# A change to a kernel

A Trainium2 kernel in raw Bass. Each change is traced through the code before it is run; then its result is given, and at the end why.

## The inputs

From the reference program:

~~~python
D_MODEL = 2048
BATCH = 1
SEQ = 1024
DEPTH = 1
DEC_BATCH = 1
DEC_SEQ = 32
PAST_LEN = 512
CHUNK = 64
HEAD_DIM = 64
MIX_WIDTH = D_MODEL
N_HEADS_TOTAL = MIX_WIDTH // HEAD_DIM
H_A = 3 * N_HEADS_TOTAL // 8
H_B = 3 * N_HEADS_TOTAL // 8
H_B_KV = H_B // 3
H_C = N_HEADS_TOTAL - H_A - H_B
W_A = H_A * HEAD_DIM
W_B = H_B * HEAD_DIM
KV_B = H_B_KV * HEAD_DIM
W_C = H_C * HEAD_DIM
SB_BLOCK = 128
WINDOW = 128
B_PREV_CHUNKS = WINDOW // CHUNK
C_PREV_CHUNKS = 8
C_REACH = C_PREV_CHUNKS * CHUNK
REL_CLIP = 128
NORM_EPS = 1e-6
MASK_VALUE = -1e30
SPLIT_SIZES = (W_A, W_A, W_A, W_A, W_B, KV_B, KV_B, W_B, W_C, W_C, W_C, W_C)
D_IN = sum(SPLIT_SIZES)
kernel_name = 'hybrid_streaming_sb_swa_chunkband_step'
_drawn_inputs = setup_inputs
def setup_inputs(seed: int = 0) -> dict:
    key = jax.random.key(seed)
    ks = jax.random.split(key, 14)
    lb, lc = min(WINDOW, PAST_LEN), min(C_REACH, PAST_LEN)
    f32 = jnp.float32
    return {
        'x_prompt': jax.random.normal(ks[0], (BATCH, SEQ, D_MODEL), f32),
        'x_sample': jax.random.normal(ks[1], (DEC_BATCH, DEC_SEQ, D_MODEL), f32),
        'cache_a_k': jax.random.normal(ks[2], (DEPTH, DEC_BATCH, PAST_LEN, H_A, HEAD_DIM), f32),
        'cache_a_v': jax.random.normal(ks[3], (DEPTH, DEC_BATCH, PAST_LEN, H_A, HEAD_DIM), f32),
        'cache_b_k': jax.random.normal(ks[4], (DEPTH, DEC_BATCH, lb, H_B_KV, HEAD_DIM), f32),
        'cache_b_v': jax.random.normal(ks[5], (DEPTH, DEC_BATCH, lb, H_B_KV, HEAD_DIM), f32),
        'cache_c_k': jax.random.normal(ks[6], (DEPTH, DEC_BATCH, lc, H_C, HEAD_DIM), f32),
        'cache_c_v': jax.random.normal(ks[7], (DEPTH, DEC_BATCH, lc, H_C, HEAD_DIM), f32),
        'norm_pre': 1.0 + 0.1 * jax.random.normal(ks[8], (DEPTH, D_MODEL), f32),
        'norm_post': 1.0 + 0.1 * jax.random.normal(ks[9], (DEPTH, D_MODEL), f32),
        'w_in': jax.random.normal(ks[10], (DEPTH, D_MODEL, D_IN), f32) * D_MODEL ** -0.5,
        'w_out': jax.random.normal(ks[11], (DEPTH, MIX_WIDTH, D_MODEL), f32) * MIX_WIDTH ** -0.5,
        'attn_sinks': 0.5 * jax.random.normal(ks[12], (DEPTH, H_B), f32),
        'rel_bias': 0.1 * jax.random.normal(ks[13], (DEPTH, H_C, 2 * REL_CLIP + 1), f32),
    }
def setup_inputs(seed=0):
    import zlib
    import numpy as np
    out = dict(_drawn_inputs(seed))
    spreads = {}
    factors = {'attn_sinks': 6.947, 'rel_bias': 7.318}
    for name, (base, spread) in spreads.items():
        noise = np.random.default_rng([zlib.crc32(name.encode()), seed]).standard_normal(out[name].shape)
        drawn = base * np.exp(spread * noise) if base else spread * noise
        out[name] = jnp.asarray(drawn.astype(out[name].dtype))
    for name, factor in factors.items():
        out[name] = (out[name] * factor).astype(out[name].dtype)
    return out
~~~

## The kernel

This version passes the check below. Parts that the changes do not touch are left out, as marked.

~~~python
from contextlib import ExitStack
import concourse.bass as bass
import numpy as np
from concourse import mybir
F32, F32R, BF16 = mybir.dt.float32, mybir.dt.float32r, mybir.dt.bfloat16
ALU, ACT, AX = mybir.AluOpType, mybir.ActivationFunctionType, mybir.AxisListType
P = 128
D = 2048
KT = D // P
SEQ, DEC, PAST = 1024, 32, 512
TOK = SEQ + DEC
GROUPS = 3
GN = TOK // GROUPS
DH = 64
CHUNK = 64
H_A, H_B, H_BKV, H_C = 12, 12, 4, 8
W_A, W_B, KV_B, W_C = H_A * DH, H_B * DH, H_BKV * DH, H_C * DH
NA, NB, NC = H_A // 2, H_BKV // 2, H_C // 2
REP = H_B // H_BKV
WINDOW, CLIP = 128, 128
EPS = 1e-6
# ... lines 22 to 24 left out
A_Q, A_K, A_V, A_G = 0, W_A, 2 * W_A, 3 * W_A
# ... lines 26 to 29 left out
PIECE = 512
RING = 4
TILES = 4 * NA + (2 + 2 * REP) * NB + 4 * NC
PAIRS = NA + REP * NB + NC
TT = SEQ // P
TR = 7
GATE_PARTS = 8
BQ = 4 * P
# ... lines 38 to 51 left out
def build(nc, x_prompt, x_sample, cache_a_k, cache_a_v, cache_b_k, cache_b_v, cache_c_k, cache_c_v,
          norm_pre, norm_post, w_in, w_out, attn_sinks, rel_bias, alibi,
          y_prompt, y_sample, ak_p, av_p, ak_s, av_s, bk_p, bv_p, bk_s, bv_s, ck_p, cv_p, ck_s, cv_s):
    ctx = ExitStack()
    with ctx:
        def sb(name, shape, dt=F32):
            return ctx.enter_context(nc.sbuf_tensor(name, shape, dt))
        def sem(name):
            return ctx.enter_context(nc.semaphore(name))
        act_hi_t = sb("act_hi", [P, KT * TOK + P - DEC], F32R)
        act_lo_t = sb("act_lo", [P, KT * TOK + P - DEC], F32R)
        act_hi = act_hi_t[:, 0:KT * TOK].rearrange("p (k t) -> p k t", k=KT)
        act_lo = act_lo_t[:, 0:KT * TOK].rearrange("p (k t) -> p k t", k=KT)
        w_raw = sb("w_raw", [P, RING, PIECE])
        w_hi = sb("w_hi", [P, RING, PIECE], F32R)
        w_lo = sb("w_lo", [P, RING, PIECE], F32R)
        arena = sb("arena", [P, 11616])
        at = [0]
        def cut(n):
            at[0] += n
            return arena[:, at[0] - n:at[0]]
        kT = cut(TOK + P - DEC)
        qT, gT, oT = cut(TOK), cut(TOK), cut(TOK)
        v_nat = cut(9 * P).rearrange("p (b c) -> p b c", b=9)
        kc = cut(4 * P).rearrange("p (b c) -> p b c", b=4)
        vc = cut(4 * P).rearrange("p (b c) -> p b c", b=4)
        kcT = cut(4 * P)
        work0 = at[0]
        work = cut(4608)
        k_nat = work[:, 0:9 * P].rearrange("p (b c) -> p b c", b=9)
        e_buf = [work[:, 512 * i:512 * i + 512] for i in (0, 1)]
        sp_buf = [work[:, 512 * i:512 * i + 512] for i in (2, 3)]
        r_buf = [work[:, 512 * i:512 * i + 512] for i in (4, 5)]
        wt_buf = [work[:, 512 * i:512 * i + 512] for i in (6, 7)]
# ... lines 86 to 93 stand in the diff
                 [w_raw[:, 2 * i:2 * i + 2, :].rearrange("p a b -> p (a b)") for i in (0, 1)]]
        mask_c = sb("mask_c", [P, 640])
        ident = sb("ident", [P, P])
        neg_tri = sb("neg_tri", [P, P])
        neg_ones = sb("neg_ones", [P, P])
        ident_b = sb("ident_b", [P, P], BF16)
        mask_b = sb("mask_b", [P, P], BF16)
        small = sb("small", [P, 170])
        ssq, var = small[:, 0:9], small[:, 9:18]
# ... lines 103 to 112 stand in the diff
        X = 3
        O_BANK = 7
# ... lines 115 to 121 stand in the diff
        consts = sem("consts")
        rel_in, ext_made, ext_out, toep_out = sem("rel_in"), sem("ext_made"), sem("ext_out"), sem("toep_out")
        raw_in = [sem(f"raw_in{i}") for i in range(RING)]
        hi_made, lo_made, piece_used = sem("hi_made"), sem("lo_made"), sem("piece_used")
        proj_done, proj_out = sem("proj_done"), sem("proj_out")
        tr_done, tr_out = sem("tr_done"), sem("tr_out")
        kc_in, vc_in = sem("kc_in"), sem("vc_in")
        k_stored, v_stored, cache_moved = sem("k_stored"), sem("v_stored"), sem("cache_moved")
        z_ready, e_ready, e_capped, l_ready = sem("z_ready"), sem("e_ready"), sem("e_capped"), sem("l_ready")
        sp_ready, r_ready, t_done, w_ready, pv_done = (sem(n) for n in ("sp_ready", "r_ready", "t_done", "w_ready", "pv_done"))
        gate_exp, gate_made = sem("gate_exp"), sem("gate_made")
        o_done, mix_made, mix_stored = sem("o_done"), sem("mix_made"), sem("mix_stored")
        bias_in, bias_made = sem("bias_in"), sem("bias_made")
        s_ready, s_biased, p_exp, den_made, p_normed = (sem(n) for n in ("s_ready", "s_biased", "p_exp", "den_made", "p_normed"))
        pt_done, pt_out, bpv_done = sem("pt_done"), sem("pt_out"), sem("bpv_done")
        mixed_in = [sem(f"mixed_in{i}") for i in range(4)]
        mx_hi, mx_lo = sem("mx_hi"), sem("mx_lo")
        post_in = [sem("post_in0"), sem("post_in1")]
        y_done, y_sq, y_out = sem("y_done"), sem("y_sq"), sem("y_out")
        yv_sum, yv_var, yv_std, yv_rstd = (sem(n) for n in ("yv_sum", "yv_var", "yv_std", "yv_rstd"))
        res_in = [sem("res_in0"), sem("res_in1")]
        fin_made, y_stored = sem("fin_made"), sem("y_stored")
        w_in_v = w_in[0].rearrange("(k p) c -> p k c", p=P)
        w_out_v = w_out[0].rearrange("(k p) c -> p k c", p=P)
        CONSTS = 9
        passed = {e.engine: sem(f"passed_{n}") for n, e in (("pe", nc.tensor), ("dve", nc.vector), ("pool", nc.gpsimd))}
        def a_tile(i, n):
            return 4 * i + n
        def b_tile(b, n):
            return 4 * NA + (2 + 2 * REP) * b + n
        def c_tile(c, n):
            return 4 * NA + (2 + 2 * REP) * NB + 4 * c + n
        def stored(kind, i, r=0):
            if kind == "a":
                return 16 * i + 1
            if kind == "b":
                return 16 * NA + 32 * (REP * i + r) + 1
# ... lines 159 to 167 left out
        TOKSETS = ((0, 1, 2, 3), (4, 5, 6, 7, 8))
# ... lines 169 to 178 left out
        def _(sp):
            def cols(T, base, halves=None):
                for q in range(4):
                    if not (isinstance(T, int) and T == 0):
                        sp.wait_ge(lo_made, 4 * T + q - 3)
                    dst = w_raw[:, q, :].rearrange("p (k c) -> p k c", k=4)
                    if halves is None:
                        sp.dma_start(dst, w_in_v[:, 4 * q:4 * q + 4, bass.ds(base, P)]).then_inc(raw_in[q], 16)
                    else:
                        for s, b in enumerate(halves):
                            sp.dma_start(dst[:, :, 64 * s:64 * s + 64],
                                         w_in_v[:, 4 * q:4 * q + 4, bass.ds(b, 64)]).then_inc(raw_in[q], 8 * 2)
            def caches(kind, i):
                _, pair, kv = numbers(kind, i)
                if not isinstance(i, int) or kind != "a" or i > 0:
# ... lines 194 to 196 left out
                for cache, dst, s in ((ck, kc, kc_in), (cv, vc, vc_in)):
                    src = cache[0, 0].rearrange("(b p) h d -> p b (h d)", p=P)
                    sp.dma_start(dst[:, 0:nb, :], src[:, :, bass.ds(P * i, P)]).then_inc(s, 16)
            def store(kind, i, which):
# ... lines 201 to 203 left out
                src, s = ((k_nat, k_stored), (v_nat, v_stored))[which]
# ... lines 205 to 207 left out
                sp.dma_start(prompt[0, 0].rearrange("(b p) h d -> p b (h d)", p=P)[:, :, bass.ds(P * i, P)],
                             src[:, (SEQ - keep) // P:8, :]).then_inc(s, 16)
                sp.dma_start(sample[0, 0].rearrange("t h d -> t (h d)")[total - DEC:total, bass.ds(P * i, P)],
                             src[0:DEC, 8, :]).then_inc(s, 16)
            def store_mixed(pair, rows):
                sp.wait_ge(mix_made, 3 * pair + 4)
                n = P // len(rows)
                for s, row in enumerate(rows):
                    sp.dma_start(mixed_d[bass.ds(row, n), :], oT[n * s:n * s + n, :]).then_inc(mix_stored, 16)
            def unit_a(i, nxt):
                caches("a", i)
                cols(a_tile(i, 1), A_V + P * i)
                cols(a_tile(i, 2), A_Q + P * i)
                cols(a_tile(i, 3), A_G + P * i)
                store("a", i, 0)
# ... lines 223 to 238 stand in the diff
            sp.dma_start(toep_d, bass.AP(ext_d, P - 1, [[384, H_C], [-1, P], [1, 2 * P]])).then_inc(toep_out, 16)
            sp.wait_ge(x_lo, 4 * (TT + 1))
            unit_a(0, lambda: cols(a_tile(1, 0), A_K + P))
            with sp.Fori(1, NA - 1) as i:
                unit_a(i, lambda: cols(a_tile(i + 1, 0), A_K + P * i + P))
            unit_a(NA - 1, lambda: cols(b_tile(0, 0), B_K))
            for b in range(NB):
                caches("b", b)
                cols(b_tile(b, 1), B_V + P * b)
                for r in range(REP):
                    h0 = 2 * REP * b + r
                    pair = NA + REP * b + r
                    cols(b_tile(b, 2 + 2 * r), None, [B_Q + DH * h0, B_Q + DH * (h0 + REP)])
                    if r == 1:
                        store("b", b, 1)
                    if r:
                        store_mixed(pair - 1, [W_A + DH * (h0 - 1), W_A + DH * (h0 - 1 + REP)])
                    sp.wait_ge(o_done, 3 * pair)
                    for s in (0, 1):
                        sp.dma_start(bias[:, s, 0:2 * P], alibi[h0 + REP * s]).then_inc(bias_in, 16)
                        sp.dma_start(sink_in[:, s:s + 1],
                                     attn_sinks[0, h0 + REP * s:h0 + REP * s + 1].partition_broadcast(P)).then_inc(bias_in, 16)
                    cols(b_tile(b, 3 + 2 * r), None, [B_G + DH * h0, B_G + DH * (h0 + REP)])
                    if r == 0:
                        store("b", b, 0)
                if b + 1 < NB:
                    cols(b_tile(b + 1, 0), B_K + P * (b + 1))
                else:
                    cols(c_tile(0, 0), C_K)
                store_mixed(pair, [W_A + DH * h0, W_A + DH * (h0 + REP)])
            def unit_c(c, nxt):
                caches("c", c)
                cols(c_tile(c, 1), C_V + P * c)
                cols(c_tile(c, 2), C_Q + P * c)
                for s in (0, 1):
                    sp.dma_start(bias[:, s, 3 * P:5 * P], toep_d[bass.ds(2 * c + s, 1)].rearrange("o q k -> (o q) k")).then_inc(bias_in, 16)
                cols(c_tile(c, 3), C_G + P * c)
                store("c", c, 0)
                if nxt:
                    cols(c_tile(c + 1, 0), C_K + P * c + P)
                else:
                    for k in range(RING):
                        out_piece(0, 0, k)
                store("c", c, 1)
                if not nxt:
                    sp.wait_ge(proj_done, 3 * TILES)
                    sp.wait_ge(mix_stored, MIX_ALL - 16)
                    for j in range(4):
                        mixed_load(4 * j, min(4 * j + 4, KT - 1), mixed_in[j])
                store_mixed(NA + REP * NB + c, [W_A + W_B + P * c])
            def out_piece(g, n, k):
                pc = P3 + KT * NCH * g + KT * n + k
                sp.wait_ge(lo_made, pc - 3)
                sp.dma_start(w_raw[:, k % RING, :], w_out_v[:, k, bass.ds(PIECE * n, PIECE)]).then_inc(raw_in[k % RING], 16)
# ... lines 293 to 301 left out
            def gain_chunk(g, n):
                if not (g == 0 and n < 2):
                    sp.wait_ge(y_out, out_count(NCH * g + n - 1))
                sp.dma_start(post_gain[n % 2], norm_post[0, PIECE * n:PIECE * n + PIECE].partition_broadcast(P)).then_inc(post_in[n % 2], 16)
            def residual(g, e):
# ... lines 307 to 310 left out
                if tt < TT:
                    sp.dma_start(x_res[g][half], x_prompt[0, P * tt:P * tt + P, c]).then_inc(res_in[half], 16)
                else:
                    sp.dma_start(x_res[g][half][0:DEC, :], x_sample[0, :, c]).then_inc(res_in[half], 16)
            halves = 2 * len(TOKSETS[0])
            for g in range(2):
                for n in range(NCH):
                    gain_chunk(g, n)
                    for k in range(RING, KT):
# ... lines 320 to 325 left out
                    elif g == 0:
                        for k in range(RING):
                            out_piece(1, 0, k)
                        residual(0, 0)
                        residual(0, 1)
            sp.wait_ge(lo_made, P3 + 2 * KT * NCH)
            for e in range(halves, 2 * (TT + 1)):
                residual(1, e)
        @block.tensor
        def _(pe):
            mm = nc.tensor.matmul
            def wait_for(s, value, apart):
                if apart:
# ... lines 339 to 385 stand in the diff
                    if lot == 4:
                        pe.wait_ge(tr_out, TR * kvn + g + 1)
                    if g < 2:
                        for n in range(4):
                            t = 4 * g + n
                            last = nc.tensor.transpose(bank(b, P, P, P * n), src[:, P * t:P * t + P], ident[:, :])
                    else:
                        last = nc.tensor.transpose(bank(b, P, DEC), src[:, SEQ:TOK], ident[:, :])
                    last.then_inc(tr_done, 1)
            def turn_cache(kvn, nb):
                pe.wait_ge(kc_in, 16 * (kvn + 1))
                for n in range(nb):
                    last = nc.tensor.transpose(bank(X + 3, P, P, P * n), kc[:, n, :], ident[:, :])
                last.then_inc(tr_done, 1)
            def stick_breaking(i, T, pair, kvn):
                pe.wait_ge(proj_out, 3 * (T + 2) + 6)
                pe.wait_ge(tr_out, TR * kvn + TR)
                base = NSTEP_A * i
                def scores(t):
                    zb = X + t % 4
                    if t >= 4:
                        pe.wait_ge(w_ready, base + t - 3)
                    if t < len(A_STEPS):
                        j, h, kt, c0, _ = A_STEPS[t]
                        hp = slice(DH * h, DH * h + DH)
                        last = mm(bank(zb, BQ - c0, P, c0), kT[hp, P * kt:P * kt + P], qT[hp, BQ * j + c0:BQ * j + BQ],
                                  start=True, stop=False, skip_group_check=True)
                        if kt >= 4 * j:
                            last = mm(bank(zb, P, P, c0), ident_b[:, :], mask_b[:, :], start=False, stop=False,
                                      skip_group_check=True)
                    else:
                        h = t - len(A_STEPS)
                        hp = slice(DH * h, DH * h + DH)
                        for blk in range(5):
                            keys = kcT[hp, P * blk:P * blk + P] if blk < 4 else kT[hp, SEQ:SEQ + P]
                            mm(bank(zb, DEC, P, DEC * blk), keys, qT[hp, SEQ:TOK], start=(blk == 0), stop=False,
                               skip_group_check=True)
                        last = mm(bank(zb, DEC, P, DEC * 4), ident_b[:, :], mask_b[:, 0:DEC],
                                  start=False, stop=False, skip_group_check=True)
                    last.then_inc(z_ready, 1)
                def suffix(t):
# ... lines 427 to 429 left out
                    if t < len(A_STEPS):
                        j, h, kt, c0, pos = A_STEPS[t]
                        last = mm(bank(zb, BQ - c0, P, c0), neg_tri[:, :], sp_t[:, c0:BQ], start=False, stop=(pos == 0),
                                  skip_group_check=True)
                        if pos:
                            pe.wait_ge(r_ready, R_BEFORE[-1] * i + R_BEFORE[t])
                            c1 = A_STEPS[t - 1][3]
                            last = mm(bank(zb, BQ - c1, P, c1), neg_ones[:, :], r_buf[pos % 2][:, c1:BQ],
                                      start=False, stop=True, skip_group_check=True)
                    else:
                        mm(bank(zb, 5 * DEC), neg_tri[:, :], sp_t[:, 0:5 * DEC], start=False, stop=False,
                           skip_group_check=True)
                        for blk in range(1, 5):
                            later = sp_t[:, DEC * blk:DEC * blk + DEC].unsqueeze(1).broadcast_to([P, blk, DEC])
                            last = mm(bank(zb, DEC * blk), neg_ones[:, :], later, start=False, stop=(blk == 4),
                                      skip_group_check=True)
                    last.then_inc(t_done, 1)
                def values(t):
# ... lines 448 to 451 left out
                    if t < len(A_STEPS):
                        j, h, kt, c0, pos = A_STEPS[t]
                        hp = slice(DH * h, DH * h + DH)
                        last = mm(ps[hp, 512 * O_BANK + c0:512 * O_BANK + BQ], v_nat[:, kt, hp], wt[:, c0:BQ],
                                  start=(pos == 0), stop=(kt == 0), skip_group_check=True)
                    else:
                        h = t - len(A_STEPS)
                        hp = slice(DH * h, DH * h + DH)
                        for blk in range(5):
                            rows = P if blk < 4 else DEC
                            v = vc[:, blk, hp] if blk < 4 else v_nat[0:DEC, 8, hp]
                            last = mm(ps[hp, 512 * O_BANK:512 * O_BANK + DEC], v, wt[0:rows, DEC * blk:DEC * blk + DEC],
                                      start=(blk == 0), stop=(blk == 4), skip_group_check=True)
                    last.then_inc(o_done if t in ENDS_A else pv_done, 1)
                pe.wait_ge(vc_in, 16 * (kvn + 1))
                pe.wait_ge(proj_out, 3 * (T + 3) + 6)
# ... lines 468 to 474 left out
            def band(n, nb, T, pair, kvn):
                pe.wait_ge(proj_out, 3 * T + 6)
                pe.wait_ge(tr_out, TR * kvn + TR)
                pe.wait_ge(vc_in, 16 * (kvn + 1))
                pe.wait_ge(proj_out, 3 * T + 9)
# ... lines 480 to 483 left out
                def scores(t):
# ... lines 485 to 489 left out
                    if m < TT:
                        nk = keys_of(m)
                        k0 = P * (m + 1) - nk
                        for c in range(0, nk, 512):
                            w = min(512, nk - c)
                            last = mm(bank(sb_, w, P, c), qT[hp, P * m:P * m + P], kT[hp, k0 + c:k0 + c + w],
                                      start=True, stop=True, skip_group_check=True)
                    else:
                        mm(bank(sb_, nc_keys, DEC), qT[hp, SEQ:TOK], kcT[hp, 0:nc_keys], start=True, stop=True,
                           skip_group_check=True)
                        last = mm(bank(sb_, DEC, DEC, nc_keys), qT[hp, SEQ:TOK], kT[hp, SEQ:TOK],
                                  start=(nc_keys == 512), stop=True, skip_group_check=True)
                    last.then_inc(s_ready, 1)
                def turn_p(t):
# ... lines 504 to 508 left out
                    if m < TT:
                        for c in range(keys_of(m) // P):
                            last = nc.tensor.transpose(bank(0, P, P, P * c), s[:, P * c:P * c + P], ident[:, :])
                    else:
                        for c in range(nc_keys // P):
                            nc.tensor.transpose(bank(0, DEC, P, DEC * c), s[0:DEC, P * c:P * c + P], ident[0:DEC, 0:DEC])
                        c = nc_keys // P
                        last = nc.tensor.transpose(bank(0, DEC, DEC, DEC * c), s[0:DEC, nc_keys:nc_keys + DEC],
                                                   ident[0:DEC, 0:DEC])
                    last.then_inc(pt_done, 1)
                def values(t):
# ... lines 520 to 525 left out
                    if m < TT:
                        nk = keys_of(m) // P
                        out = ps[hp, 512 * O_BANK + P * (m % 4):512 * O_BANK + P * (m % 4) + P]
                        for c in range(nk):
                            last = mm(out, v_nat[:, m + 1 - nk + c, hp], pT[:, P * c:P * c + P],
                                      start=(c == 0), stop=(c == nk - 1), skip_group_check=True)
                    else:
                        out = ps[hp, 512 * O_BANK:512 * O_BANK + DEC]
                        for c in range(nc_keys // P):
                            mm(out, vc[:, c, hp], pT[:, DEC * c:DEC * c + DEC], start=(c == 0), stop=False,
                               skip_group_check=True)
                        c = nc_keys // P
                        last = mm(out, v_nat[0:DEC, 8, hp], pT[0:DEC, DEC * c:DEC * c + DEC], start=False, stop=True,
                                  skip_group_check=True)
                    last.then_inc(o_done if t in ENDS_B else bpv_done, 1)
                pe.wait_ge(proj_out, 3 * T + 9)
                for t in range(NSTEP_B + 3):
                    if t < NSTEP_B:
                        scores(t)
                    if 0 <= t - 2 < NSTEP_B:
                        turn_p(t - 2)
# ... lines 547 to 553 stand in the diff
                turn_cache(kvn, 1 if kind == "b" else 4)
                project(T + 2)
                pe.wait_ge(proj_out, 3 * (T + 1) + 6)
                turn_rows(oT, kvn, 4)
                project(T + 3)
            with pe.Fori(0, NA) as i:
# ... lines 560 to 565 stand in the diff
                for r in range(REP):
                    if r:
# ... lines 568 to 577 stand in the diff
                ends = LAST_PIECES if last_chunk else END_PIECES
                by_piece = [(k, j) for k in range(KT - ends) for j in range(len(toks))]
                by_tile = [(k, j) for j in range(len(toks)) for k in range(KT - ends, KT)]
                for k, j in by_piece + by_tile:
                    if j == 0:
                        if first:
                            pe.wait_ge(mx_lo, k + 1)
                        pe.wait_ge(lo_made, P3 + KT * (NCH * g + n) + k + 1)
                    if k == 0 and not first:
                        before = (0, NCH * len(TOKSETS[0]))[g] + len(toks) * n + j - len(toks) + 1
                        if g == 1 and isinstance(n, int) and n == 0:
                            before = min(j + 1, len(TOKSETS[0])) + (NCH - 1) * len(TOKSETS[0])
                        pe.wait_ge(y_out, before)
                    th = act_hi_t[:, TOK * k + P * toks[j]:TOK * k + P * toks[j] + P]
                    tl = act_lo_t[:, TOK * k + P * toks[j]:TOK * k + P * toks[j] + P]
                    mm(bank(j), th, w_hi[:, k % RING, :], start=(k == 0), stop=False)
                    mm(bank(j), th, w_lo[:, k % RING, :], start=False, stop=False)
                    last = mm(bank(j), tl, w_hi[:, k % RING, :], start=False, stop=(k == KT - 1))
                    if k == KT - 1:
                        last.then_inc(y_done, 1)
                    elif j == len(toks) - 1:
                        last.then_inc(piece_used, 1)
            out_chunk(0, 0, True)
            with pe.Fori(1, NCH) as n:
                out_chunk(0, n, False)
            out_chunk(1, 0, False)
            with pe.Fori(1, NCH - 1) as n:
                out_chunk(1, n, False)
            out_chunk(1, NCH - 1, False, True)
# ... lines 607 to 638 stand in the diff
                    if q < 3:
                        act.wait_ge(piece_used, 3 * T + q + 1)
                    else:
                        act.wait_ge(proj_done, 3 * T + 3)
                    fn(w_hi[:, q, :], w_raw[:, q, :], ACT.Copy).then_inc(hi_made, 1)
            def rows_out(dst, kvn, lot):
                for g in range(3):
                    act.wait_ge(tr_done, TR * kvn + lot + g + 1)
                    if g < 2:
                        fn(dst[:, 4 * g:4 * g + 4, :], bank(X + g).rearrange("p (b c) -> p b c", b=4),
                           ACT.Copy).then_inc(tr_out, 1)
                    else:
                        fn(dst[0:DEC, 8, :], bank(X + g, P, DEC), ACT.Copy).then_inc(tr_out, 1)
            def keys_out(kind, kvn):
# ... lines 653 to 655 left out
                act.wait_ge(tr_done, TR * kvn + 4)
                fn(kcT[:, 0:P * nb], bank(X + 3, P * nb), ACT.Copy).then_inc(tr_out, 1)
# ... lines 658 to 660 left out
            def gate(T, pair, kvn, st):
                act.wait_ge(proj_out, 3 * T + 6)
                act.wait_ge(tr_done, TR * kvn + TR)
                act.wait_ge(mix_stored, st)
                fn(oT[:, :], gT[:, :], ACT.Exp, scale=-1.0).then_inc(gate_exp, 1)
# ... lines 666 to 670 left out
            def stick_breaking(i, pair, kvn):
# ... lines 672 to 675 left out
                for t in range(NSTEP_A + 2):
                    if t < NSTEP_A:
# ... lines 678 to 681 left out
                        fn(e_buf[t % 2][:, a:b], bank(X + t % 4, b - a, P, a), ACT.Exp).then_inc(e_ready, 1)
                    u = t - 1
                    if 0 <= u < NSTEP_A:
                        a, b = span(u)
                        act.wait_ge(e_capped, base + u + 1)
                        fn(e_buf[u % 2][:, a:b], e_buf[u % 2][:, a:b], ACT.Ln, bias=1.0).then_inc(l_ready, 1)
                    u = t - 2
                    if u >= 0:
# ... lines 690 to 693 left out
                        fn(wt_buf[u % 2][:, a:b], bank(X + u % 4, b - a, P, a), ACT.Exp).then_inc(w_ready, 1)
            def band(n, nb, pair):
                base = NSTEP_B * n
                ncb = 1 if nb == 2 else 4
                for t in range(NSTEP_B + 2):
                    if t < NSTEP_B:
# ... lines 700 to 704 left out
                        fn(s, s, ACT.Exp, bias=neg_max[0:rows, t:t + 1], scale=-1.0,
                           accum_out=row_sum[0:rows, t:t + 1]).then_inc(p_exp, 1)
                    u = t - 2
                    if u >= 0:
# ... lines 709 to 712 left out
                        if m < TT:
                            nk = P * min(m + 1, nb)
                            fn(pT_buf[u % 2][:, 0:nk], bank(0, nk), ACT.Copy).then_inc(pt_out, 1)
                        else:
                            c = DEC * ncb
                            fn(pT_buf[u % 2][:, 0:c], bank(0, c), ACT.Copy)
                            fn(pT_buf[u % 2][0:DEC, c:c + DEC], bank(0, DEC, DEC, c), ACT.Copy).then_inc(pt_out, 1)
# ... lines 720 to 763 left out
            def mixed_hi(k):
                act.wait_ge(mixed_in[k // 4], 16 if k < KT - 1 else 32)
                fn(act_hi[:, k, :], act_lo[:, k, :].bitcast(F32), ACT.Copy).then_inc(mx_hi, 1)
            for k in range(4):
                mixed_hi(k)
            def std_of(tt):
                rows = P if tt < TT else DEC
                act.wait_ge(yv_var, tt + 1)
                fn(std_y[0:rows, tt:tt + 1], var_y[0:rows, tt:tt + 1], ACT.Sqrt).then_inc(yv_std, 1)
            def squares(g, n, j):
                rows = P if TOKSETS[g][j] < TT else DEC
                act.wait_ge(y_done, out_count(NCH * g + n) + j + 1)
                fn(y[0:rows, j, PIECE * n:PIECE * n + PIECE], bank(j, 512, rows), ACT.Square,
                   accum_out=ssq_y[0:rows, 4 * TOKSETS[g][j] + n:4 * TOKSETS[g][j] + n + 1]).then_inc(y_sq, 1)
            def next_hi(g, n, k):
                act.wait_ge(raw_in[k % RING], R3 + 16 * (4 * (NCH * g + n) + k // 4) + 32)
                if k < KT - 1:
                    act.wait_ge(piece_used, 3 * TILES + (KT - 1) * (NCH * g + n) + k + 1)
                else:
                    act.wait_ge(y_done, out_count(NCH * g + n + 1))
                fn(w_hi[:, k % RING, :], w_raw[:, k % RING, :], ACT.Copy).then_inc(hi_made, 1)
            for g in (0, 1):
                for n in range(NCH):
# ... lines 787 to 806 left out
                    for k in range(KT - END_PIECES, KT):
# ... lines 808 to 810 left out
        def _(dve):
            v = nc.vector
            for g in range(GROUPS):
                v.memset(small[:, 150 + g:151 + g], 0.0).then_inc(proj_out, 1)
            v.memset(small[:, 155:156], 0.0).then_inc(mix_made, 1)
            v.memset(kT[:, TOK:TOK + P - DEC], 0.0)
            v.memset(act_hi_t[:, KT * TOK:].bitcast(F32), 0.0)
            v.memset(act_lo_t[:, KT * TOK:].bitcast(F32), 0.0)
            dve.wait_ge(rel_in, 16)
            v.tensor_copy(ext[:, 0:P], tab[:, 2 * CLIP:2 * CLIP + 1].broadcast_to([H_C, P])).then_inc(ext_made, 1)
            v.tensor_copy(ext[:, P:P + 2 * CLIP], tab[:, 2 * CLIP - 1::-1]).then_inc(ext_made, 1)
            dve.wait_ge(gain_in, 16)
            def refined_rstd(r, var_, s, n):
                t = newton[0:r.shape[0], :]
                v.reciprocal(r, r).then_inc(s, 1)
                dve.wait_ge(s, 4 * n + 1)
                v.scalar_tensor_tensor(t, r, var_, r, ALU.mult, ALU.mult).then_inc(s, 1)
                dve.wait_ge(s, 4 * n + 2)
                v.tensor_scalar(t, t, -0.5, 1.5, ALU.mult, ALU.add).then_inc(s, 1)
# ... lines 830 to 866 stand in the diff
                        for g in range(GROUPS):
                            dve.wait_ge(proj_done, 3 * T + g + 1)
                            d = dst[:, GN * g:GN * g + GN]
                            if scale is None:
                                v.tensor_copy(d, bank(g, GN)).then_inc(proj_out, 1)
                            else:
                                v.tensor_scalar(d, bank(g, GN), scale, None, ALU.mult).then_inc(proj_out, 1)
                    low(4 * T + 4 + q, q)
            def make_gate(pair, c):
                part = slice(TOK // GATE_PARTS * c, TOK // GATE_PARTS * (c + 1))
                made = 3 * GATE_PARTS * pair + 3 * c
                dve.wait_ge(gate_exp, pair + 1)
                v.tensor_scalar(oT[:, part], oT[:, part], 1.0, None, ALU.add).then_inc(gate_made, 1)
                dve.wait_ge(gate_made, made + 1)
                v.reciprocal(oT[:, part], oT[:, part]).then_inc(gate_made, 1)
                dve.wait_ge(gate_made, made + 2)
                v.tensor_tensor(gT[:, part], gT[:, part], oT[:, part], ALU.mult).then_inc(gate_made, 1)
            def mix(pair, n):
# ... lines 885 to 887 left out
                v.tensor_tensor(oT[:, a:b], bank(O_BANK, b - a), gT[:, a:b], ALU.mult).then_inc(mix_made, 1)
# ... lines 889 to 912 left out
            def band(n, nb, pair):
                base = NSTEP_B * n
                ncb = 1 if nb == 2 else 4
                for t in range(NSTEP_B + 1):
                    if t == 11:
                        mix(pair, 0)
                    if t < NSTEP_B:
# ... lines 920 to 930 left out
                        v.tensor_tensor_reduce(out=s_buf[t % 3][0:rows, 0:nk], in0=bank(X + 2 * (t % 2), nk, rows),
                                               in1=bias[0:rows, h, a:a + nk], scale=-1.0,
                                               scalar=neg_sink[0:rows, h:h + 1] if nb == 2 else -NEG,
                                               op0=ALU.add, op1=ALU.min, accum_out=neg_max[0:rows, t:t + 1]).then_inc(s_biased, 1)
# ... lines 935 to 937 left out
                    if u >= 0:
# ... lines 939 to 946 left out
                        v.tensor_scalar(s, s, r, None, ALU.mult).then_inc(p_normed, 1)
# ... lines 948 to 957 left out
            with dve.Fori(0, NB) as b:
# ... lines 959 to 962 left out
                for r in range(REP):
                    tile(T + 2 + 2 * r, qT, SCALE)
                    tile(T + 3 + 2 * r, gT)
                    dve.wait_ge(bias_in, 64 * (REP * b + r + 1))
                    v.tensor_scalar(neg_sink[:, :], sink_in[:, :], -1.0, None, ALU.mult).then_inc(bias_made, 1)
# ... lines 968 to 970 left out
            with dve.Fori(0, NC) as c:
# ... lines 972 to 977 left out
                dve.wait_ge(bias_in, 64 * REP * NB + 32 * c + 32)
                for h in (0, 1):
                    v.tensor_scalar(bias[:, h, 0:3 * P], mask_c[:, 0:3 * P], bias[:, h, 3 * P:3 * P + 1], None, ALU.add)
                    last = v.tensor_tensor(bias[:, h, 4 * P:5 * P], bias[:, h, 4 * P:5 * P], mask_c[:, 4 * P:5 * P], ALU.add)
                last.then_inc(bias_made, 1)
# ... lines 983 to 992 left out
            def with_gain(g, n, j):
# ... lines 994 to 996 left out
                v.tensor_tensor(y[0:rows, j, PIECE * n:PIECE * n + PIECE], bank(j, 512, rows),
                                post_gain[n % 2][0:rows, :], ALU.mult).then_inc(y_out, 1)
# ... lines 999 to 1134 left out
~~~

## The check

Each version is built for the chip and then run in the instruction-level simulator with its race detector on. The run must end, and the outputs must be finite and agree with the reference within bounds. A version can fail by a data race, a semaphore race, a deadlock, NaN or inf, wrong values, a read of memory that it has not written, or a refusal by the build. The simulator fills memory that was never written with NaN and refuses most reads of bytes that still belong to an earlier tile. The race detector takes semaphore waits and drains, with what follows from them, as order. Queue order serves between TensorE's matmuls and transposes, except in the row-tile case below; on another engine it does not order a compute instruction's write after an earlier compute instruction's read, whatever the distance. It also counts as data races, when nothing orders them, two engines on one PSUM bank and 32-partition quadrant, reads included; two matmuls from different row tiles of one tiling mode into one bank and quadrant; and two Pool instructions in which different Q7 cores both read or both write the same 16 partitions, the cores being counted from each operand's start partition. A wait on an engine's compute instruction covers its earlier compute instructions. Most reads of SBUF or PSUM bytes last written under another tensor's name are refused, padding included.

## Change 1, to the kernel above

~~~diff
--- before.py
+++ after.py
@@ -86,8 +86,9 @@
         s_buf = [work[:, 640 * i:640 * i + 640] for i in (0, 1, 2)]
         pT_buf = [work[:, 640 * i:640 * i + 640] for i in (3, 4)]
         bias = work[:, 3200:4480].rearrange("p (h c) -> p h c", h=2)
-        x_t = [arena[:, 1152 + D * i:1152 + D * i + D] for i in (0, 1)]
-        pre_gain = arena[:, 1152 + 2 * D:1152 + 3 * D]
+        x_t = [arena[:, 1152 + D * i:1152 + D * i + D] for i in range(3)]
+        pre_gain = arena[:, 1152 + 3 * D:1152 + 4 * D]
+        squares_x = arena[:, 1152 + 4 * D:1152 + 4 * D + D // 2].bitcast(BF16)
         y = arena[:, 0:5 * D].rearrange("p (t c) -> p t c", t=5)
         post_gain = [arena[:, 5 * D + 512 * i:5 * D + 512 * i + 512] for i in (0, 1)]
         x_res = [[arena[:, 4 * D + 1024 * i:4 * D + 1024 * i + 1024] for i in (0, 1)],
@@ -103,10 +104,10 @@
         neg_max, row_sum, rden = (small[:, 20 + 18 * i:38 + 18 * i] for i in range(3))
         sink_in, neg_sink = small[:, 92:94], small[:, 94:96]
         ssq_y = small[:, 96:132]
-        std_x, std_y, newton = small[:, 141:143], small[:, 160:169], small[:, 144:145]
+        std_x, std_y, newton = small[:, 141:144], small[:, 160:169], small[:, 144:145]
         var_y = small[:, 132:141]
-        tab = work[0:H_C, 2048:2048 + 2 * CLIP + 1]
-        ext = work[0:H_C, 2560:2560 + 384]
+        tab = arena[0:H_C, 10400:10400 + 2 * CLIP + 1]
+        ext = arena[0:H_C, 10400 + 2 * P + 8:10400 + 2 * P + 8 + 384]
         ps = ctx.enter_context(nc.psum_tensor("ps", [P, 8 * 512], F32))
         def bank(b, n=512, r=P, c=0):
             return ps[0:r, 512 * b + c:512 * b + c + n]
@@ -115,7 +116,7 @@
         mixed_d = nc.dram_tensor("mixed_scratch", (D, TOK), F32, kind="Internal").ap()
         ext_d = nc.dram_tensor("rel_ext", (H_C, 384), F32, kind="Internal")
         toep_d = nc.dram_tensor("rel_toeplitz", (H_C, P, 2 * P), F32, kind="Internal").ap()
-        x_in = [sem("x_in0"), sem("x_in1")]
+        x_in = [sem(f"x_in{i}") for i in range(3)]
         gain_in = sem("gain_in")
         x_sq, x_var, x_std, x_rstd, x_norm = (sem(n) for n in ("x_sq", "x_var", "x_std", "x_rstd", "x_norm"))
         xt_done, x_hi, x_lo = sem("xt_done"), sem("x_hi"), sem("x_lo")
@@ -223,16 +224,17 @@
                 nxt()
                 store("a", i, 1)
                 store_mixed(i, [P * i])
-            sp.dma_start(x_t[0], x_prompt[0, 0:P, :]).then_inc(x_in[0], 16)
-            sp.dma_start(x_t[1], x_prompt[0, P:2 * P, :]).then_inc(x_in[1], 16)
-            sp.dma_start(pre_gain, norm_pre[0].partition_broadcast(P)).then_inc(gain_in, 16)
-            cols(0, A_K)
-            with sp.Fori(0, TT // 2 - 1) as i:
-                for s in (0, 1):
-                    sp.wait_ge(xt_done, 4 * (2 * i + s) + 4)
-                    sp.dma_start(x_t[s], x_prompt[0, bass.ds(P * (2 * i + 2 + s), P), :]).then_inc(x_in[s], 16)
-            sp.wait_ge(xt_done, 4 * (TT - 2) + 4)
-            sp.dma_start(x_t[0][0:DEC, :], x_sample[0]).then_inc(x_in[0], 16)
+            for t in range(TT + 1):
+                if t >= 3:
+                    sp.wait_ge(xt_done, 4 * (t - 3) + 4)
+                if t < TT:
+                    sp.dma_start(x_t[t % 3], x_prompt[0, P * t:P * t + P, :]).then_inc(x_in[t % 3], 16)
+                else:
+                    sp.dma_start(x_t[t % 3][0:DEC, :], x_sample[0]).then_inc(x_in[t % 3], 16)
+                if t == 0:
+                    sp.dma_start(pre_gain, norm_pre[0].partition_broadcast(P)).then_inc(gain_in, 16)
+                if t == 2:
+                    cols(0, A_K)
             sp.wait_ge(ext_made, 2)
             sp.dma_start(ext_d.ap(), ext).then_inc(ext_out, 16)
             sp.wait_ge(ext_out, 16)
@@ -339,47 +341,53 @@
                     wait_apart(pe, s, value)
                 else:
                     pe.wait_ge(s, value)
-            def x_tile(t, s, rows):
+            def x_tile(t):
+                rows = P if t < TT else DEC
                 for g in range(4):
-                    b = (0, 1, 2, 7)[g]
                     pe.wait_ge(x_norm, t + 1)
-                    if not (isinstance(t, int) and t == 0):
+                    if t:
                         pe.wait_ge(x_lo, 4 * t + g - 3)
                     for c in range(4):
-                        last = nc.tensor.transpose(ps[:, 512 * b + rows * c:512 * b + rows * c + rows],
-                                                   x_t[s][0:rows, P * (4 * g + c):P * (4 * g + c) + P],
+                        last = nc.tensor.transpose(bank(X + g, rows, P, rows * c),
+                                                   x_t[t % 3][0:rows, P * (4 * g + c):P * (4 * g + c) + P],
                                                    ident[0:rows, 0:rows])
                     last.then_inc(xt_done, 1)
-            pe.wait_ge(consts, CONSTS)
-            x_tile(0, 0, P)
-            x_tile(1, 1, P)
-            with pe.Fori(1, TT // 2) as i:
-                x_tile(2 * i, 0, P)
-                x_tile(2 * i + 1, 1, P)
-            x_tile(TT, 0, DEC)
-            pe.wait_ge(x_lo, 4 * (TT + 1))
+            def product(g, q):
+                for kk in range(4):
+                    k = 4 * q + kk
+                    wh, wl = w_hi[:, q, P * kk:P * kk + P], w_lo[:, q, P * kk:P * kk + P]
+                    ah, al = act_hi[:, k, GN * g:GN * g + GN], act_lo[:, k, GN * g:GN * g + GN]
+                    mm(bank(g, GN), wh, ah, start=(k == 0), stop=False)
+                    mm(bank(g, GN), wh, al, start=False, stop=False)
+                    last = mm(bank(g, GN), wl, ah, start=False, stop=(k == KT - 1))
+                return last
             def project(T):
                 for q in range(4):
                     pe.wait_ge(lo_made, 4 * T + q + 1)
                     for g in range(GROUPS):
                         if q == 0:
                             pe.wait_ge(proj_out, 3 * T + g + 1)
-                        for kk in range(4):
-                            k = 4 * q + kk
-                            wh, wl = w_hi[:, q, P * kk:P * kk + P], w_lo[:, q, P * kk:P * kk + P]
-                            ah, al = act_hi[:, k, GN * g:GN * g + GN], act_lo[:, k, GN * g:GN * g + GN]
-                            mm(bank(g, GN), wh, ah, start=(k == 0), stop=False)
-                            mm(bank(g, GN), wh, al, start=False, stop=False)
-                            last = mm(bank(g, GN), wl, ah, start=False, stop=(k == KT - 1))
+                        last = product(g, q)
                         if q == 3:
                             last.then_inc(proj_done, 1)
                     if q < 3:
                         last.then_inc(piece_used, 1)
-            def turn(src, b, blocks, rows, cols, sem_at):
-                for n, c in enumerate(blocks):
-                    last = nc.tensor.transpose(ps[0:cols, 512 * b + P * n:512 * b + P * n + P if rows == P else 512 * b + P * n + rows],
-                                               src(c), ident[0:rows, 0:rows])
-                last.then_inc(tr_done, 1)
+            def first_project(g):
+                pe.wait_ge(x_lo, 4 * (3 * g + 3))
+                pe.wait_ge(proj_out, g + 1)
+                for q in range(4):
+                    pe.wait_ge(lo_made, q + 1)
+                    last = product(g, q)
+                    if q == 3:
+                        last.then_inc(proj_done, 1)
+                    elif g == GROUPS - 1:
+                        last.then_inc(piece_used, 1)
+            pe.wait_ge(consts, CONSTS)
+            for t in range(TT + 1):
+                x_tile(t)
+                if t in (3, 6):
+                    first_project(t // 3 - 1)
+            first_project(GROUPS - 1)
             def turn_rows(src, kvn, lot):
                 for g in range(3):
                     b = X + g
@@ -547,7 +555,6 @@
                     if 0 <= t - 3:
                         values(t - 3)
             def key_values(kind, T, kvn):
-                project(T)
                 project(T + 1)
                 pe.wait_ge(proj_out, 3 * T + 6)
                 turn_rows(kT, kvn, 0)
@@ -560,6 +567,7 @@
                 T, pair, kvn = numbers("a", i)
                 key_values("a", T, kvn)
                 stick_breaking(i, T, pair, kvn)
+                project(T + 4)
             with pe.Fori(0, NB) as b:
                 T, pair, kvn = numbers("b", b)
                 key_values("b", T, kvn)
@@ -568,10 +576,15 @@
                         project(T + 2 + 2 * r)
                         project(T + 3 + 2 * r)
                     band(REP * b + r, 2, T + 2 + 2 * r, pair + r, kvn)
-            with pe.Fori(0, NC) as c:
+                project(T + 2 + 2 * REP)
+            def unit_c(c):
                 T, pair, kvn = numbers("c", c)
                 key_values("c", T, kvn)
                 band(REP * NB + c, 5, T + 2, pair, kvn)
+            with pe.Fori(0, NC - 1) as c:
+                unit_c(c)
+                project(4 * NA + (2 + 2 * REP) * NB + 4 * c + 4)
+            unit_c(NC - 1)
             pe.wait_ge(mix_made, 3 * PAIRS + 1)
             def out_chunk(g, n, first, last_chunk=False):
                 toks = TOKSETS[g]
@@ -607,32 +620,27 @@
         @block.scalar
         def _(act):
             fn = nc.scalar.activation
-            def x_std_of(t, s, rows, cs):
-                act.wait_ge(x_in[s], cs)
-                fn(ps[0:rows, 512 * X:512 * X + D], x_t[s][0:rows, :], ACT.Square,
-                   accum_out=ssq[0:rows, s:s + 1]).then_inc(x_sq, 1)
+            def x_std_of(t):
+                rows = P if t < TT else DEC
+                act.wait_ge(x_in[t % 3], 16 * (t // 3 + 1))
+                fn(squares_x[0:rows, :], x_t[t % 3][0:rows, :], ACT.Square, accum_out=ssq[0:rows, t:t + 1]).then_inc(x_sq, 1)
                 act.wait_ge(x_var, t + 1)
-                fn(std_x[0:rows, s:s + 1], var[0:rows, s:s + 1], ACT.Sqrt).then_inc(x_std, 1)
-            def x_high(t, rows):
+                fn(std_x[0:rows, t % 3:t % 3 + 1], var[0:rows, t:t + 1], ACT.Sqrt).then_inc(x_std, 1)
+            def x_high(t):
+                rows = P if t < TT else DEC
                 for g in range(4):
                     act.wait_ge(xt_done, 4 * t + g + 1)
-                    b = (0, 1, 2, 7)[g]
-                    fn(act_hi[:, 4 * g:4 * g + 4, bass.ds(P * t, rows)],
-                       bank(b, 4 * rows).rearrange("p (k t) -> p k t", k=4), ACT.Copy).then_inc(x_hi, 1)
-            x_std_of(0, 0, P, 16)
-            with act.Fori(0, TT // 2 - 1) as i:
-                x_std_of(2 * i + 1, 1, P, 16 * i + 16)
-                x_high(2 * i, P)
-                x_std_of(2 * i + 2, 0, P, 16 * i + 32)
-                x_high(2 * i + 1, P)
-            x_std_of(TT - 1, 1, P, 16 * (TT // 2))
-            x_high(TT - 2, P)
-            x_std_of(TT, 0, DEC, 16 * (TT // 2) + 16)
-            x_high(TT - 1, P)
-            x_high(TT, DEC)
-            for q in range(4):
-                act.wait_ge(raw_in[q], 16)
-                fn(w_hi[:, q, :], w_raw[:, q, :], ACT.Copy).then_inc(hi_made, 1)
+                    fn(act_hi[:, 4 * g:4 * g + 4, P * t:P * t + rows],
+                       bank(X + g, 4 * rows).rearrange("p (k t) -> p k t", k=4), ACT.Copy).then_inc(x_hi, 1)
+            x_std_of(0)
+            for t in range(TT + 1):
+                if t < TT:
+                    x_std_of(t + 1)
+                x_high(t)
+                if t == 1:
+                    for q in range(4):
+                        act.wait_ge(raw_in[q], 16)
+                        fn(w_hi[:, q, :], w_raw[:, q, :], ACT.Copy).then_inc(hi_made, 1)
             def split(T, raw):
                 for q in range(4):
                     act.wait_ge(raw_in[q], raw)
@@ -830,37 +838,34 @@
                 dve.wait_ge(s, 4 * n + 3)
                 v.tensor_tensor(r, r, t, ALU.mult).then_inc(s, 1)
                 dve.wait_ge(s, 4 * n + 4)
-            def x_scale(t, s, rows):
+            def x_scale(t):
+                rows = P if t < TT else DEC
+                r, var_ = std_x[0:rows, t % 3:t % 3 + 1], var[0:rows, t:t + 1]
                 dve.wait_ge(x_sq, t + 1)
-                v.tensor_scalar(var[0:rows, s:s + 1], ssq[0:rows, s:s + 1], 1.0 / D, EPS, ALU.mult, ALU.add).then_inc(x_var, 1)
+                v.tensor_scalar(var_, ssq[0:rows, t:t + 1], 1.0 / D, EPS, ALU.mult, ALU.add).then_inc(x_var, 1)
                 dve.wait_ge(x_std, t + 1)
-                refined_rstd(std_x[0:rows, s:s + 1], var[0:rows, s:s + 1], x_rstd, t)
-                v.scalar_tensor_tensor(x_t[s][0:rows, :], x_t[s][0:rows, :], std_x[0:rows, s:s + 1], pre_gain[0:rows, :],
+                refined_rstd(r, var_, x_rstd, t)
+                v.scalar_tensor_tensor(x_t[t % 3][0:rows, :], x_t[t % 3][0:rows, :], r, pre_gain[0:rows, :],
                                        ALU.mult, ALU.mult).then_inc(x_norm, 1)
-            def x_low(t, rows):
+            def x_low(t):
+                rows = P if t < TT else DEC
                 for g in range(4):
                     dve.wait_ge(x_hi, 4 * t + g + 1)
-                    b = (0, 1, 2, 7)[g]
-                    v.tensor_tensor(act_lo[:, 4 * g:4 * g + 4, bass.ds(P * t, rows)],
-                                    bank(b, 4 * rows).rearrange("p (k t) -> p k t", k=4),
-                                    act_hi[:, 4 * g:4 * g + 4, bass.ds(P * t, rows)].bitcast(F32),
+                    v.tensor_tensor(act_lo[:, 4 * g:4 * g + 4, P * t:P * t + rows],
+                                    bank(X + g, 4 * rows).rearrange("p (k t) -> p k t", k=4),
+                                    act_hi[:, 4 * g:4 * g + 4, P * t:P * t + rows].bitcast(F32),
                                     ALU.subtract).then_inc(x_lo, 1)
-            x_scale(0, 0, P)
-            with dve.Fori(0, TT // 2 - 1) as i:
-                x_scale(2 * i + 1, 1, P)
-                x_low(2 * i, P)
-                x_scale(2 * i + 2, 0, P)
-                x_low(2 * i + 1, P)
-            x_scale(TT - 1, 1, P)
-            x_low(TT - 2, P)
-            x_scale(TT, 0, DEC)
-            x_low(TT - 1, P)
-            x_low(TT, DEC)
             def low(pc, q):
                 dve.wait_ge(hi_made, pc + 1)
                 v.tensor_tensor(w_lo[:, q, :], w_raw[:, q, :], w_hi[:, q, :].bitcast(F32), ALU.subtract).then_inc(lo_made, 1)
-            for q in range(4):
-                low(q, q)
+            x_scale(0)
+            for t in range(TT + 1):
+                if t < TT:
+                    x_scale(t + 1)
+                x_low(t)
+                if t == 1:
+                    for q in range(4):
+                        low(q, q)
             def tile(T, dst, scale=None):
                 for q in range(4):
                     if q == 3:
~~~

### Trace

1. Inventory in diff order.
 - Arena views: `x_t` gets three slots, `pre_gain` moves, and a bf16 view `squares_x` is new.
 - `std_x` gets three columns, and `tab` and `ext` move.
 - `x_in` becomes three semaphores.
 - SP: static loop over 9 token tiles, with `cols(0, A_K)` at t=2.
 - PE: `x_tile` uses banks 3..6. `product` and `first_project(g)` are new and interleave T=0 with the transposes; `turn` is gone.
 - PE: `project(T)` leaves `key_values` and goes to the loop ends; the c loop is peeled.
 - ACT and DVE: static loops, with the first weight split at t=1 and `ssq`/`var` indexed by t.

2. Arena columns. kT is 0..1152, qT ends at 2208, gT at 3264, oT at 4320, v_nat at 5472, kc at 5984, vc at 6496, kcT at 7008, and work runs 7008..11616. x_t slots are 1152..3200, 3200..5248 and 5248..7296. pre_gain is 7296..9344. squares_x is 9344..10368 (1024 fp32 words, 2048 bf16). tab is 10400..10657 and ext is 10664..11048. All are disjoint and below 11616. The pad memset of kT at 1056..1152 touches none of them.

3. Small columns. `std_x` takes 141..143, between `var_y` (132..140) and `newton` (144). `ssq` 0..8 and `var` 9..17 hold nine tiles each. No printed view collides.

4. x loads. Tile t waits `xt_done` at 4(t-3)+4: t=3 at 4, t=5 at 12, t=8 at 24. That is every transpose of tile t-3, the last reader of the slot. Those followed `x_norm`, which followed the ACT Square read. ACT waits for 16, 32 or 48 on `x_in[t % 3]`: t=8 uses x_in2 at 48, its third DMA. Each DMA on one semaphore is issued only after its predecessor was consumed, so no two of them share a wait.

5. Could the repeated write of `squares_x` race? `x_std_of(t)` waits `x_var` t+1, which DVE raises after `x_sq` t+1, so Square t has completed before Square t+1 starts. Sqrt into `std_x[t%3]` waits `x_var` t+1, issued after DVE's use of tile t-3; that wait covers DVE's earlier instructions. The newton chain still waits 4n+1..4n+4 with n=t.

6. Is a bf16 Square output legal? It goes to SBUF, so the 4-byte PSUM write rule does not arise. The sum lands in fp32 `ssq`; the Trainium skill's page on ScalarE activation tables says the accumulator adds the fp32 results. The rounded squares are read by nobody. The start at word 9344 is aligned. The size-changing `bitcast(BF16)` gives 2048 columns, matching the input of D columns.

7. PSUM in the prologue. `x_tile(t)` group g writes bank 3+g after `x_lo` 4t+g-3, DVE's last read of that bank for tile t-1. ACT reads it after `xt_done`, DVE after `x_hi`, so those two never meet on one bank. Square no longer writes banks 3..6, which would have collided. `first_project` uses banks 0..2, which no prologue engine touches otherwise.

8. Does `first_project` read activations too early? g=0 reads tokens 0..351 and waits `x_lo` 12, tiles 0..2, tokens below 384. g=1 reads 352..703 and waits 24, tokens below 768. g=2 reads 704..1055 and waits 36, all nine tiles. Later ACT and DVE writes, tile 3 on during g=0 and tile 6 on during g=1, begin at 384 and 768 within each k row, so bytes are disjoint.

9. Weights. `lo_made` q+1 for q=0..3 comes from `low(q, q)` at DVE t=1, after ACT's hi copies at t=1, after `raw_in[q]` 16. SP issues `cols(0)` after three loads and with no wait. `piece_used` rises only in g=2, three times; `proj_done` rises once per g, total 3. These are the old totals. ACT overwrites `w_hi[q]` for the next tile after `piece_used` q+1, or `proj_done` 3 for q=3, so groups 0 and 1 have already read it; DVE's `w_lo` write follows `hi_made`.

10. Could the interleaving deadlock? PE passes `x_tile(3)` with `x_norm` 4 and `x_lo` up to 12, from DVE t=2. `first_project(0)` then needs `x_lo` 12 and `lo_made` 4, both already behind DVE's position. `x_std_of(4)` at ACT t=3 needs the load released by `xt_done` 8. `first_project(1)` needs 24, reached at DVE t=5; `x_tile(6)` needed 24 itself. The prologue of ACT and DVE never waits for `proj_done`, so no cycle forms.

11. `proj_out` starts at 3 from the memsets, so g+1 is met by them, while DVE's real copies follow `proj_done`. In the arena, `tile(0, kT)` writes kT only, clear of every x slot. DVE reaches it after all `x_low`.

12. Removed wait: PE's `x_lo` 36 before `project`. `first_project(2)` has `4 * (3 * g + 3)` = 36, so the first `turn_rows` into banks 3..5 is still after the last DVE read. SP keeps its own `x_lo` 36 before `unit_a(0)`, so kc at 5472 is loaded after x_t[2] is dead.

13. Moved tab and ext against later use. They now lie under `wt_buf`. SP waits `ext_made` 2, then `ext_out` 16, before issuing the kc DMA. PE's `turn_cache` waits `kc_in`, then `tr_done`/`tr_out` lead to scores and ACT's first `wt_buf` write. The ext DMA read is ordered before it. The `rel_in` load's issuing line is not printed, but DVE waits for it.

14. PE order after the prologue. Unit a: T+1, T+2, T+3, then T+4 at the end, the next unit's T. After i=5, T+4 = 24 = b_tile(0,0). Unit b ends with T+2+2*REP, the next b or c_tile(0,0). c loops 0..2 project the next tile and `unit_c(NC - 1)` adds none. Every tile is projected once, in the old sequence with the same neighbours. Bank 0 between the last `turn_p` and the moved projection is the same adjacency, with `values` of the last step between; its wait line is left out.

15. `turn` has no printed caller, and `turn_rows`, `turn_cache` and `turn_p` are separate. `numbers` with an int c is not printed, but the same helper is called with Python ints in SP's `unit_a(0)`.

16. Weighing. No printed line yields a race, cycle, stale read or miscount. The riskiest new access is `first_project` reading act_hi/act_lo while later tiles are written, closed by `pe.wait_ge(x_lo, 4 * (3 * g + 3))`. The remaining doubt is the bf16 view and unseen helper or Pool lines. The forecast is a pass.

Verdict before the run: it passes the check (chance of passing: 87 in 100).

### Result

The version passed the check.

## Why change 1 passed

A near version failed with a data race:

~~~text
RaceCondition: Single-core race (core 0)
READ(w_hi) without proper synchronization with prior op WRITE(w_hi) which is Activation instruction #59, but this READ is only synchronized with Activation instructions through #58.
Prior Instruction I-7187 : ACT Activation wait:S[piece_used]>=R[Activation_tmp_7184] out=[dt.float32r@w_hi_set:[[2048, 128], [1, 512]]] in=[dt.float32@w_raw_set:[[2048, 128], [1, 512]], 0, 1, 0] func=ActivationFunctionType.Copy  update:S[hi_made]++1
[cut]
~~~

From that version to this one:

~~~diff
--- before.py
+++ after.py
@@ -556,5 +556,4 @@
                         values(t - 3)
             def key_values(kind, T, kvn):
-                project(T)
                 project(T + 1)
                 pe.wait_ge(proj_out, 3 * T + 6)
@@ -569,4 +568,5 @@
                 key_values("a", T, kvn)
                 stick_breaking(i, T, pair, kvn)
+                project(T + 4)
             with pe.Fori(0, NB) as b:
                 T, pair, kvn = numbers("b", b)
@@ -577,8 +577,13 @@
                         project(T + 3 + 2 * r)
                     band(REP * b + r, 2, T + 2 + 2 * r, pair + r, kvn)
-            with pe.Fori(0, NC) as c:
+                project(T + 2 + 2 * REP)
+            def unit_c(c):
                 T, pair, kvn = numbers("c", c)
                 key_values("c", T, kvn)
                 band(REP * NB + c, 5, T + 2, pair, kvn)
+            with pe.Fori(0, NC - 1) as c:
+                unit_c(c)
+                project(4 * NA + (2 + 2 * REP) * NB + 4 * c + 4)
+            unit_c(NC - 1)
             pe.wait_ge(mix_made, 3 * PAIRS + 1)
             def out_chunk(g, n, first, last_chunk=False):
~~~

The change projects tile 0 early, in `first_project`, so here the `project(T)` that opened each unit goes, and each unit but the last ends by projecting the next unit's first tile; the other calls keep their tiles. The easiest break is projecting tile 0 twice. The near version did that: `key_values` still began with `project(T)`. At T=0 its `pe.wait_ge(lo_made, 4 * T + q + 1)` asks for only 1..4, met since the prologue. `first_project(2)` had meanwhile raised `piece_used`, letting ACT write the next tile into `w_hi`.

The message fits. The printed prologue gives ACT 18 Square/Sqrt, 36 `x_high` and 4 `w_hi` copies, 58 in all. Activation #59, waiting on `piece_used` and writing `w_hi`, is then likely tile 1's first split. PE is ordered only through #58. The reading matmul is not named; `project(0)` is likely.

The passing version removes `project(T)` there and ends each unit with the next tile: `project(T + 4)`, `project(T + 2 + 2 * REP)`, and in the shortened c loop `project(4 * NA + (2 + 2 * REP) * NB + 4 * c + 4)`, with none after `unit_c(NC - 1)`. The first in-loop projection is `project(1)`, whose wait begins at `lo_made` 5, behind `hi_made` 5 and so behind #59.

The deciding rule comes from code and message: a read of a reused buffer needs a wait or an explicit drain, or what follows from them, that reaches its latest writer.

On a chip. No chip run of this version is shown, and a pass in the simulator leaves that open.

The trace in hindsight. The forecast was right. Step 14 decided it: "Every tile is projected once, in the old sequence"; units run T+1, T+2, T+3, then T+4, and 4·6 = 24 is `b_tile(0,0)`. Step 9 supplies the other half, the `piece_used` release that made a second reading of tile 0 unsafe. Step 16 ranked the `act_hi`/`act_lo` reads as riskiest, while the near run broke on `w_hi`. Steps 13, 14 and 15 leaned in part on left-out lines (the `rel_in` load, the wait in `values`, `numbers`); the pass settles those for the checker, along with the bf16 view.

To carry over. When a loop's first tile is peeled into a prologue, list the tile numbers actually consumed across prologue, loop ends and the peeled last trip. A repeated tile's wait asks only for that tile's own writes, so it does not order the read after the buffer's next writer, which the first reading has already released.
